# A change to a kernel

A Trainium2 kernel in Tile. Each change is traced through the code before it is run; then its result is given, and at the end why.

## The inputs

From the reference program:

~~~python
D_MODEL = 1024
BATCH = 1
SEQ = 1024
DEPTH = 1
DEC_BATCH = 8
DEC_SEQ = 1
PAST_LEN = 2048
PAGE_SIZE = 128
N_HEADS = 8
D_NOPE = 64
D_ROPE = 32
D_V = 64
Q_RANK = 384
KV_RANK = 256
ROPE_THETA = 10000.0
SM_SCALE = (D_NOPE + D_ROPE) ** -0.5
Q_BLOCK = 128
D_POOL = 512
POOL_WINDOWS = (2, 4, 8, 16)
N_POOL_GROUPS = len(POOL_WINDOWS)
POOL_GROUP = D_POOL // N_POOL_GROUPS
POOL_OUT_GROUP = D_MODEL // N_POOL_GROUPS
POOL_STATE = max(POOL_WINDOWS) - 1
D_FF = ((8 * D_MODEL // 3 + 255) // 256) * 256
IN_COLS = Q_RANK + KV_RANK + D_ROPE + D_POOL + 2 * D_MODEL
EPS = 1e-6
kernel_name = "mla_pool_parallel_gated_adaln_step"
_drawn_inputs = setup_inputs
def setup_inputs(seed: int = 0) -> dict:
    key = jax.random.key(seed)
    ks = iter(jax.random.split(key, 40))
    f32 = jnp.float32
    def nrm(shape, scale):
        return jax.random.normal(next(ks), shape, f32) * scale
    def gain(n):
        return 1.0 + 0.05 * jax.random.normal(next(ks), (DEPTH, n), f32)
    n_pages = PAST_LEN // PAGE_SIZE
    n_phys = (5 * DEC_BATCH * n_pages) // 4
    perm = jax.random.permutation(next(ks), n_phys)[: DEC_BATCH * n_pages]
    page_table = perm.reshape(DEC_BATCH, n_pages).astype(jnp.int32)
    return {
        "x_prompt": nrm((BATCH, SEQ, D_MODEL), 1.0),
        "x_sample": nrm((DEC_BATCH, DEC_SEQ, D_MODEL), 1.0),
        "cache_kv_latent": nrm((DEPTH, n_phys, PAGE_SIZE, KV_RANK), 1.0),
        "cache_k_rope": nrm((DEPTH, n_phys, PAGE_SIZE, D_ROPE), 1.0),
        "state_pool": nrm((DEPTH, DEC_BATCH, POOL_STATE, D_POOL), 1.0),
        "page_table": page_table,
        "c_prompt": nrm((BATCH, D_MODEL), 1.0),
        "c_sample": nrm((DEC_BATCH, D_MODEL), 1.0),
        "w_ada": nrm((DEPTH, D_MODEL, 6 * D_MODEL), D_MODEL ** -0.5),
        "b_ada": nrm((DEPTH, 6 * D_MODEL), 0.02),
        "g_norm1": gain(D_MODEL),
        "w_in": nrm((DEPTH, D_MODEL, IN_COLS), D_MODEL ** -0.5),
        "g_q_lat": gain(Q_RANK),
        "w_uq": nrm((DEPTH, Q_RANK, N_HEADS, D_NOPE + D_ROPE), Q_RANK ** -0.5),
        "g_kv_lat": gain(KV_RANK),
        "g_q_nope": gain(D_NOPE),
        "g_q_rope": gain(D_ROPE),
        "g_k_nope": gain(D_NOPE),
        "g_k_rope": gain(D_ROPE),
        "w_uk": nrm((DEPTH, KV_RANK, N_HEADS, D_NOPE), KV_RANK ** -0.5),
        "w_uv": nrm((DEPTH, KV_RANK, N_HEADS, D_V), KV_RANK ** -0.5),
        "w_attn_o": nrm((DEPTH, N_HEADS, D_V, D_MODEL), (N_HEADS * D_V) ** -0.5),
        "w_pool": nrm((DEPTH, N_POOL_GROUPS, POOL_GROUP, POOL_OUT_GROUP), POOL_GROUP ** -0.5),
        "s_pool": gain(D_MODEL),
        "w_out": nrm((DEPTH, D_MODEL, D_MODEL), D_MODEL ** -0.5),
        "g_norm2": gain(D_MODEL),
        "w_gu": nrm((DEPTH, D_MODEL, 2 * D_FF), D_MODEL ** -0.5),
        "w_down": nrm((DEPTH, D_FF, D_MODEL), D_FF ** -0.5),
    }
def setup_inputs(seed=0):
    import zlib
    import numpy as np
    out = dict(_drawn_inputs(seed))
    spreads = {}
    factors = {'cache_kv_latent': 4.802,
     'cache_k_rope': 8.0,
     'g_q_lat': 8.0,
     'g_q_nope': 8.0,
     'g_q_rope': 8.0,
     'g_k_nope': 8.0,
     's_pool': 3.064}
    for name, (base, spread) in spreads.items():
        noise = np.random.default_rng([zlib.crc32(name.encode()), seed]).standard_normal(out[name].shape)
        drawn = base * np.exp(spread * noise) if base else spread * noise
        out[name] = __import__('jax').numpy.asarray(drawn.astype(out[name].dtype))
    for name, factor in factors.items():
        out[name] = (out[name] * factor).astype(out[name].dtype)
    return out
~~~

## The kernel

This version passes the check below. Parts that the changes do not touch are left out, as marked.

~~~python
import numpy as np
from contextlib import ExitStack
import concourse.bacc as bacc
import concourse.bass as bass
import concourse.tile as tile
from concourse import mybir
from concourse.bass_utils import run_bass_kernel_spmd
F32 = mybir.dt.float32
F32R = mybir.dt.float32r
I32 = mybir.dt.int32
AF = mybir.ActivationFunctionType
ALU = mybir.AluOpType
AX = mybir.AxisListType
PSUM = bass.MemoryType.PSUM
DRAM = bass.MemoryType.DRAM
P = 128
DM = 1024
S = 1024
NB = 8
T = S + NB
C3 = T // 3
NCH = 3
H = 8
DN = 64
DR = 32
DH = DN + DR
QR = 384
KR = 256
NNAT = QR + KR + DR
DP = 512
FF = 2816
NF = FF // P
PAST = 2048
PG = 128
NPG = PAST // PG
NPHYS = 5 * NB * NPG // 4
EPS = 1e-6
# ... lines 38 to 44 stand in the diff
MB = max(BATCHES)
HB = 2
WNB = 3
# ... lines 48 to 61 stand in the diff
TKP, RPP, RPK = 1, 0, 0
PGB, LNB = 3, 4
PGN, RN = 2, 3
def _mm3(nc, out, sh, sl, mh, ml, first, last):
    nc.tensor.matmul(out, sh, mh, start=first, stop=False)
    nc.tensor.matmul(out, sh, ml, start=False, stop=False)
    nc.tensor.matmul(out, sl, mh, start=False, stop=last)
class _Urgent:
    def __init__(self, tc, mark):
        self.tc, self.mark = tc, mark
# ... lines 72 to 75 left out
class _K:
    def __init__(self, tc, I, O):
        self.tc, self.nc, self.I, self.O = tc, tc.nc, I, O
        self.ada_late = None
    def hi(self, eng, dst, src):
        nc = self.nc
        if eng == "a":
            nc.scalar.activation(dst, src, AF.Copy)
        elif eng == "p":
            nc.gpsimd.tensor_scalar(dst, src, 1.0, 0.0, ALU.mult, ALU.add)
        else:
            nc.vector.tensor_copy(dst, src)
    def split(self, dh, dl, src, eng="a", leng="v"):
        self.hi(eng, dh, src)
        e = self.nc.vector if leng == "v" else self.nc.gpsimd
        e.tensor_tensor(dl, src, dh.bitcast(F32), op=ALU.subtract)
    def weights(self, pool, src, kt, width, tag, eng="a", bufs=2, hbufs=None):
        nc = self.nc
        raw = pool.tile([P, kt, width], F32, name=tag + "_raw", tag=tag + "_raw", bufs=bufs)
        nc.sync.dma_start(raw, src)
        wh = pool.tile([P, kt, width], F32R, name=tag + "_hi", tag=tag + "_hi", bufs=hbufs or bufs)
        wl = pool.tile([P, kt, width], F32R, name=tag + "_lo", tag=tag + "_lo", bufs=hbufs or bufs)
        self.split(wh, wl, raw, eng)
        return wh, wl
    def dma(self, dst, src):
        with _Urgent(self.tc, self.mark):
            self.nc.sync.dma_start(dst, src)
    def gate_weights(self, src, head=None):
        w = self.wts[self.nraw % 2].tile([P, 8, P], F32, name="wraw")
        self.nraw += 1
        x = self.nc.sync.dma_start(w, src)
# ... lines 107 to 112 left out
    def ada_unit(self, i, pool, psp, ptag, g=None, dst=None):
        nc, I = self.nc, self.I
# ... lines 115 to 117 left out
        acc = psp.tile([P, 512], F32, name="ada_ps", tag=ptag)
        for kt in range(8):
# ... lines 120 to 123 left out
        self.ada_late = lambda: self.ada_sum(i, pool, acc, g, dst)
    def ada_pair(self, kt, pool, psp, hp):
        nc, I = self.nc, self.I
        acc = psp.tile([P, 512], F32, name="ada1", tag="tp")
        for n, i in enumerate((kt, 8 + kt)):
            if n:
                w = pool.tile([P, 8, P], F32, name="wada", bufs=WADA)
            else:
                w = hp.tile([P, T], F32, name=f"w{kt}", tag=f"hh{kt}")[:, :DM].rearrange("p (k m) -> p k m", k=8)
# ... lines 133 to 138 left out
        nc.scalar.activation(e, acc[:, 0:2 * P].rearrange("p (n c) -> p n c", n=2), AF.Copy)
        for n in range(2):
            nc.tensor.matmul(acc[:, 2 * P + 9 * n:2 * P + 9 * n + 9], e[:, n], self.esel, start=True, stop=True)
        acc = acc[:, 2 * P:2 * P + 18].rearrange("p (n c) -> p n c", n=2)
        nc.vector.tensor_tensor(self.mod[:, kt:kt + 9:8, :], acc,
                                self.bada[:, kt:kt + 9:8].unsqueeze(2).to_broadcast([P, 2, 9]), op=ALU.add)
        nc.vector.tensor_scalar(self.a1[:, kt], self.mod[:, 8 + kt], 1.0, self.gvec[:, 0, kt:kt + 1], ALU.add, ALU.mult)
# ... lines 146 to 150 left out
    def ada_sum(self, i, pool, acc, g, dst):
        nc = self.nc
        e = pool.tile([P, P], F32, name="ada_e", tag="ada_e", bufs=2)
        nc.scalar.activation(e, acc[:, 0:P], AF.Copy)
        nc.tensor.matmul(acc[:, P:P + 9], e, self.esel, start=True, stop=True)
        nc.vector.tensor_scalar(self.mod[:, i, :], acc[:, P:P + 9], self.bada[:, i:i + 1], None, ALU.add)
        if g is not None:
            nc.vector.tensor_scalar(dst, self.mod[:, i, :], 1.0, g, ALU.add, ALU.mult)
    def rope(self, eng, out, x, cc, ss, tmp, heads):
        cb = cc if heads is None else cc.unsqueeze(1).to_broadcast([P, heads, DR])
        if heads is None:
            s0, s1 = ss[:, 0:16], ss[:, 16:32]
        else:
            s0 = ss[:, 0:16].unsqueeze(1).to_broadcast([P, heads, 16])
            s1 = ss[:, 16:32].unsqueeze(1).to_broadcast([P, heads, 16])
        eng.tensor_tensor(tmp[..., 0:16], x[..., 16:32], s0, op=ALU.mult)
        eng.tensor_tensor(tmp[..., 16:32], x[..., 0:16], s1, op=ALU.mult)
        eng.tensor_tensor(out, x, cb, op=ALU.mult)
        eng.tensor_tensor(out, out, tmp, op=ALU.add)
    def build(self):
        tc, nc, I, O = self.tc, self.nc, self.I, self.O
        with ExitStack() as ctx:
            const = ctx.enter_context(tc.tile_pool(name="const", bufs=1))
            dram = ctx.enter_context(tc.tile_pool(name="dram", bufs=1, space=DRAM))
            self.dram = dram
# ... lines 176 to 182 left out
            self.eps = const.tile([P, 1], F32, name="eps")
            nc.vector.memset(self.eps, EPS)
            self.sT = const.tile([P, 8, 32], F32, name="sT")
            nc.vector.memset(self.sT, 0.0)
            nc.scalar.activation(self.sT[:, :, 0:9], cT, AF.Silu)
            self.mod = const.tile([P, 48, 9], F32, name="mod")
            self.a1 = const.tile([P, 8, 9], F32, name="a1")
            self.a2 = const.tile([P, 8, 9], F32, name="a2")
            self.ones = const.tile([P, P], F32, name="ones")
            nc.vector.memset(self.ones, 1.0)
            self.sga_d = dram.tile([8, P, T], F32, name="sga_d")
            self.gB_d = dram.tile([8, P, T], F32, name="gB_d")
# ... lines 195 to 199 left out
            self.o_d = dram.tile([4, P, T], F32, name="o_d")
            with ExitStack() as c:
                hp = c.enter_context(tc.tile_pool(name="hp", bufs=1, side="right"))
# ... lines 203 to 211 left out
    def front(self, hp, outer):
        tc, nc, I, O = self.tc, self.nc, self.I, self.O
        xs = [hp.tile([P, T], F32, name=f"x{kt}", tag=f"hl{kt}") for kt in range(8)]
        with ExitStack() as c:
            pst = c.enter_context(tc.tile_pool(name="ps1t", bufs=2, space=PSUM))
            self.ps = c.enter_context(tc.tile_pool(name="ps1", bufs=6, space=PSUM))
# ... lines 218 to 226 left out
            with tc.tile_pool(name="xp", bufs=1) as xp:
                tot = xp.tile([P, T], F32, name="rstd")
                for kt in range(8):
# ... lines 230 to 235 left out
                    else:
                        sq = xp.tile([P, T], F32, name="sq", bufs=2)
# ... lines 238 to 240 left out
                for kt in range(8):
                    self.ada_pair(kt, xp, pst, hp)
                    raw = xp.tile([P, NNAT], F32, name="wnraw", bufs=WNB)
# ... lines 244 to 246 left out
                sp = self.ps.tile([P, 16], F32, name="n1", tag="mm")
# ... lines 248 to 250 left out
                rs = xp.tile([P, 9], F32, name="rs1")
# ... lines 252 to 256 left out
                for i in range(NCH):
                    rb = self.ps.tile([P, 512], F32, name="rb", tag="mm")
                    c0, n = i * 512, min(512, T - i * 512)
# ... lines 260 to 270 left out
                for kt in range(8):
                    h, sh = xp.tile([P, S], F32, name="h", bufs=HB), self.mod[:, kt, 8:9]
                    nc.vector.scalar_tensor_tensor(h, xs[kt][:, NB:], self.a1[:, kt, 8:9], rstd[:, NB:], op0=ALU.mult,
                                                   op1=ALU.mult)
                    hh = hp.tile([P, T], F32R, name="hh", tag=f"hh{kt}")
                    hl = hp.tile([P, T], F32R, name="hl", tag=f"hl{kt}")
# ... lines 277 to 297 left out
                for k in range(3):
                    raw = xp.tile([P, 768], F32, name="wqraw", tag="wada", bufs=WADA)
                    nc.sync.dma_start(raw, I["w_uq"][k * P:(k + 1) * P])
                    self.split(wqh[:, k], wql[:, k], raw, "a", "p")
                for i, nm in enumerate(("w_uk", "w_uv")):
                    for k in range(2):
                        raw = xp.tile([P, 512], F32, name="wkraw", tag="wada", bufs=WADA)
                        nc.sync.dma_start(raw, I[nm][k * P:(k + 1) * P])
                        self.split(wkh[:, i, k], wkl[:, i, k], raw, "a", "p")
            self.wts = [outer.enter_context(tc.tile_pool(name="wtp0", bufs=1, side="right"))]
            self.natural(c, pst, gains, tabs, first, wqh, wql, wkh, wkl)
    def pair(self):
        return [self.ps.tile([P, 512], F32, name=n, tag="mm") for n in ("pa", "pb")]
    def latents(self, tt, pa, pb, kt):
        cols = slice(0, P) if tt == 8 else slice(NB + tt * P, NB + (tt + 1) * P)
        for w0, w1, acc in ((0, 384, pa[:, :384]), (384, 672, pb[:, :288])):
# ... lines 314 to 316 left out
        nc, I = self.nc, self.I
# ... lines 318 to 333 left out
    def natural(self, c, pst, gains, tabs, first, wqh, wql, wkh, wkl):
        tc, nc, I, O = self.tc, self.nc, self.I, self.O
        sm = c.enter_context(tc.tile_pool(name="qsm", bufs=4))
        npool = c.enter_context(tc.tile_pool(name="nat", bufs=2))
        wk = c.enter_context(tc.tile_pool(name="qwk", bufs=2))
        gql, gkv = gains[:, 0:384], gains[:, 384:640]
        gqk, (ccq, ssq_t, cck, ssk_t) = tabs
        def norms(tt, pa, pb):
# ... lines 342 to 347 left out
            rs = sm.tile([P, 3], F32, name="rs")
# ... lines 349 to 367 left out
        def heads(tt, ql, ck, kr):
# ... lines 369 to 383 left out
            sq = wk.tile([P, H, DH], F32, name="sqq", tag="junk", bufs=1)
# ... lines 385 to 439 left out
        for _ in range(n):
# ... lines 441 to 444 left out
        self.wts.append(c.enter_context(tc.tile_pool(name="wtp1", bufs=1, side="right")))
        wt = c.enter_context(tc.tile_pool(name="wtp", bufs=2, side="right"))
        self.nraw = self.nproj = 0
        gp = c.enter_context(tc.tile_pool(name="gp", bufs=1, side="right"))
        ev = c.enter_context(tc.tile_pool(name="ev", bufs=1, side="right"))
        ps = c.enter_context(tc.tile_pool(name="psg", bufs=2, space=PSUM))
        return gp, wt, ev, ps
    def proj(self, wpool, ps, src, tag="wt", head=None):
# ... lines 453 to 460 left out
            acc = ps.tile([P, 512], F32, name="pj", tag="pj")[:, :C3]
# ... lines 462 to 465 left out
        tc, nc, I, O = self.tc, self.nc, self.I, self.O
# ... lines 467 to 513 left out
            st = ev.tile([P, NB], F32, name="st")
# ... lines 515 to 526 left out
                    pb = ps.tile([P, 512], F32, name="pj", tag="pj")[:, :C3]
# ... lines 528 to 552 left out
    def attention(self):
        tc, nc, I, O = self.tc, self.nc, self.I, self.O
        with ExitStack() as c:
            wk = c.enter_context(tc.tile_pool(name="awk", bufs=2))
            sm = c.enter_context(tc.tile_pool(name="asm", bufs=4))
            c.enter_context(tc.tile_pool(name="gap", bufs=1)).tile([P, GAP], F32, name="gap") if GAP else None
# ... lines 559 to 565 left out
            def prep(h):
# ... lines 567 to 569 left out
                for n, c0 in enumerate((0, DH)):
                    for q4 in range(2):
# ... lines 572 to 574 left out
                        cs = slice(q4 * 512, q4 * 512 + 512)
# ... lines 576 to 579 left out
            def scores(h, G):
                qh, ql, kh, kl, v = heads[h]
                pn = wk.tile([P, 2, S], F32, name="pn")
                for i in range(2):
# ... lines 584 to 597 left out
                    two = len(scs) == 2
# ... lines 599 to 607 left out
            def values(h, G, pn):
# ... lines 609 to 636 left out
                last = None
                for kp in range(G + 1):
# ... lines 639 to 641 left out
                    last = cur
                mult(G, *last)
                ot = wk.tile([DN, 256], F32, name="ot")
# ... lines 645 to 661 left out
    def decode(self):
        tc, nc, I = self.tc, self.nc, self.I
        with ExitStack() as c:
            self.ap = c.enter_context(tc.tile_pool(name="dp", bufs=1))
            self.pg = c.enter_context(tc.tile_pool(name="dpg", bufs=2))
            self.sm = c.enter_context(tc.tile_pool(name="dsm", bufs=2))
            self.ak = c.enter_context(tc.tile_pool(name="dk", bufs=1))
            self.wk = c.enter_context(tc.tile_pool(name="dwk", bufs=2))
            self.psk = c.enter_context(tc.tile_pool(name="psk", bufs=3, space=PSUM))
            self.ps = c.enter_context(tc.tile_pool(name="psd", bufs=2, space=PSUM))
# ... lines 672 to 679 left out
            for n, g in enumerate(groups):
# ... lines 681 to 688 left out
                if n in lasts:
# ... lines 690 to 693 left out
                    left = [x for x in lasts if x > n]
# ... lines 695 to 698 left out
    def decode_setup(self):
        nc, I = self.nc, self.I
        ap, wk, sm, ps = self.ap, self.wk, self.sm, self.ps
# ... lines 702 to 711 left out
        raws = []
        for k in range(2):
            raw = self.wk.tile([P, 512], F32, name="wuraw", tag="dsq")
# ... lines 715 to 775 left out
    def load_pages(self, dst, src, regs):
        for i, r in enumerate(regs):
            self.page_dmas.append(self.nc.sync.dma_start(dst[:, i], src[bass.ds(r, 1)].rearrange("o p c -> p (o c)")))
    def page_group(self, b, t4):
        nc, I = self.nc, self.I
        wk, sm, ps, ap = self.wk, self.sm, self.ps, self.ap
        if t4 == 0:
            c0 = 520 if b % 2 else 256
            for w, q in ((self.wuh, self.qah), (self.wul, self.qal)):
                nc.scalar.activation(w[:, :, c0:c0 + H], q[:, b].bitcast(F32), AF.Copy)
# ... lines 786 to 792 left out
        self.group_dmas.append(None)
# ... lines 794 to 796 left out
        self.hi(KCE, kc, pg[:, :, KR:288])
        lat = []
        for i in range(0, 4, 2):
            lh = wk.tile([P, 2, KR], F32R, name="lh", bufs=4)
            ll = wk.tile([P, 2, KR], F32R, name="ll", bufs=4)
            self.split(lh, ll, pg[:, i:i + 2, 0:KR], "a", LATL[i // 2])
            lat.append((lh, ll))
        return (b, t4, kc, lat, self.nr, self.ssq)
    def group_scores(self, b, t4, kc, lat, nr, ssq):
        nc, wk, ps = self.nc, self.wk, self.ps
        j = b - self.first_of[b]
        def turn():
# ... lines 809 to 811 left out
            nc.scalar.activation(krT, tk[:, :P], AF.Copy)
            self.turned.append((krT, b, nr, j, t4))
        c0, ck, cq = (264, 0, 256) if b % 2 else (256, H, 0)
        for i in range(4):
# ... lines 816 to 821 left out
            sq = wk.tile([P, 2, 4, DN], F32, name="dsq")
            for half, (m0, n, o) in enumerate(((0, 256, 0), (c0, 264, ck))):
                kn = self.psk.tile([P, 512], F32, name="kn", tag="kn")
                for k in range(2):
                    s = slice(k * P, (k + 1) * P)
                    _mm3(nc, kn[:, :n], lh[:, i % 2, s], ll[:, i % 2, s], self.wuh[:, k, m0:m0 + n],
                         self.wul[:, k, m0:m0 + n], k == 0, k == 1)
                nc.scalar.activation(sq[:, half].rearrange("p h d -> p (h d)"), kn[:, o:o + 256], AF.Square)
            nc.scalar.activation(nr[:, 0, j, t], kn[:, cq:cq + H], AF.Copy)
            nc.vector.tensor_reduce(ssq[:, j, t], sq.rearrange("p a h d -> p (a h) d"), axis=AX.X, op=ALU.add)
# ... lines 832 to 838 left out
    def decode_batch(self, f, m, nr, ssq):
        nc, I = self.nc, self.I
        wk, sm, ps, ap = self.wk, self.sm, self.ps, self.ap
        self.ropes(0)
        ssq, nr = ssq[:, :m], nr[:, :, :m]
        nc.scalar.activation(ssq, ssq, AF.Sqrt, scale=1.0 / DN, bias=self.eps)
        nc.vector.reciprocal(ssq, ssq)
        S = ap.tile([P, MB, NPG + 1, H], F32, name="S")[:, :m]
# ... lines 847 to 850 left out
        nc.vector.tensor_tensor(body, body, nr[:, 1], op=ALU.add)
# ... lines 852 to 863 left out
        nc.vector.tensor_tensor(S, S, mb[:, :C].rearrange("p (a b) -> p a b", b=H).unsqueeze(2).to_broadcast(
            [P, m, NPG + 1, H]), op=ALU.subtract)
        p = S
        nc.scalar.activation(p, S, AF.Exp, scale=SM)
        acc = self.psa.tile([P, 512], F32, name="dacc", tag="da")
        W = KR + 1
        regs = []
        def rnd(t):
            ln = self.pg.tile([P, MB, W], F32, name="ln", bufs=LNB)
# ... lines 873 to 877 left out
            for j in range(m):
                nc.tensor.matmul(acc[32 * j:32 * j + 8, :W], p[:, j, t], ln[:, j], start=(t == 0), stop=False,
                                 tile_position=(0, 32 * j))
        def last():
            for j in range(m):
                ls = sm.tile([1, W], F32, name="lats", bufs=1)
                nc.vector.memset(ls[:, KR:W], 1.0)
                nc.sync.dma_start(ls[:, 0:KR], self.lat_s_d[f + j:f + j + 1])
                nc.tensor.matmul(acc[32 * j:32 * j + 8, :W], p[0:1, j, NPG], ls, start=False,
# ... lines 887 to 889 left out
            for j in range(m):
                rr = sm.tile([NB, 1], F32, name="drr")
                nc.vector.reciprocal(rr, acc[32 * j:32 * j + 8, KR:W])
# ... lines 893 to 897 left out
        return [(lambda t=t: rnd(t)) for t in range(NPG)] + [last]
    def decode_out(self):
        nc, I, ps, wk = self.nc, self.I, self.ps, self.wk
        wuv = self.pg.tile([P, 2, 512], F32, name="wuv", tag="pg", bufs=PGB)
        nc.sync.dma_start(wuv, I["w_uv"].rearrange("(k p) c -> p k c", p=P))
        o = ps.tile([P, 4, NB], F32, name="dout", tag="d")
        for h in range(H):
            r0 = (h % 2) * DN
            for k in range(2):
                nc.tensor.matmul(o[r0:r0 + DN, h // 2], wuv[:, k, h * DN:(h + 1) * DN], self.oL[:, k, :, h],
                                 start=(k == 0), stop=(k == 1), tile_position=(0, r0))
# ... lines 909 to 981 stand in the diff
            onesr = xw.tile([P, P], F32R, name="onesr", bufs=1)
# ... lines 983 to 1086 stand in the diff
    pos = np.concatenate([np.arange(S), np.full(P, PAST)]).astype(f)
    ang = (pos[:, None] * inv[None, :]).astype(f)
    tab = np.concatenate([np.cos(ang), np.sin(ang)], 1).astype(f)
    ropet = np.ascontiguousarray(tab.reshape(9, P, DR).transpose(1, 0, 2))
    esel = np.zeros((4, 32, 9), f)
    esel[:, np.arange(9), np.arange(9)] = 1
    icnt = np.zeros((4, 16), f)
    for g, w in enumerate(WINDOWS):
        icnt[g] = f(1.0) / np.minimum(np.arange(16) + 1, w).astype(f)
    icnt = np.ascontiguousarray(np.broadcast_to(icnt, (P, 4, 16)))
# ... lines 1097 to 1102 left out
def _layout(inp):
# ... lines 1104 to 1106 left out
    vec = lambda v: v.reshape(-1, P).T
# ... lines 1108 to 1111 left out
    d = {
        "xT": x.T.reshape(8, P, T),
        "cT": cc.T.reshape(8, P, 9).transpose(1, 0, 2),
# ... lines 1115 to 1126 left out
        "wo_t": _coltiles(a["w_attn_o"][0].reshape(H * DN, DM)),
        "wout_t": _coltiles(a["w_out"][0]),
        "wgu_t": _coltiles(a["w_gu"][0]),
        "wdn_t": _coltiles(a["w_down"][0]),
        "ptab": np.stack([a["page_table"].reshape(-1), np.concatenate(
            [a["page_table"][sum(BATCHES[:i]):sum(BATCHES[:i]) + n].T.reshape(-1) for i, n in enumerate(BATCHES)])])[None],
# ... lines 1133 to 1137 left out
_OUT = {
    "yT": [8, P, T],
# ... lines 1140 to 1146 left out
def _program(arrays):
    nc = bacc.Bacc("TRN2", target_bir_lowering=False, num_devices=1)
    I = {k: nc.dram_tensor(k, v.shape, mybir.dt.from_np(v.dtype), kind="ExternalInput").ap() for k, v in arrays.items()}
    O = {k: nc.dram_tensor("o_" + k, s, F32, kind="ExternalOutput").ap() for k, s in _OUT.items()}
    with tile.TileContext(nc, schedule_with_timeline_sim=True) as tc:
        _K(tc, I, O).build()
    return nc
def kernel(**inputs):
    arrays = _layout(inputs)
    nc = _program(arrays)
    res = run_bass_kernel_spmd(nc, [arrays], core_ids=[0]).results[0]
    o = {k: np.asarray(res["o_" + k]) for k in _OUT}
    y = o["yT"].reshape(DM, T).T
    return (np.ascontiguousarray(y[NB:])[None],
# ... lines 1161 to 1163 left out
            np.ascontiguousarray(o["ps_p"].reshape(DP, 15).T)[None, None],
# ... lines 1165 to 1167 left out
~~~

## The check

Each version is built for the chip and then run in the instruction-level simulator with its race detector on. The run must end, and the outputs must be finite and agree with the reference within bounds. A version can fail by a data race, a semaphore race, a deadlock, NaN or inf, wrong values, a read of memory that it has not written, or a refusal by the build. The simulator fills memory that was never written with NaN and refuses most reads of bytes that still belong to an earlier tile. Tile gives a tile its slot at its first write; tiles of one tag take their slots in the order in which the code first writes them, while other ready work may be reordered; a deadlock over slots is found when the kernel is built. The race detector takes semaphore waits and drains, with what follows from them, as order. Queue order serves between TensorE's matmuls and transposes, except in the row-tile case below; on another engine it does not order a compute instruction's write after an earlier compute instruction's read, whatever the distance. It also counts as data races, when nothing orders them, two engines on one PSUM bank and 32-partition quadrant, reads included; two matmuls from different row tiles of one tiling mode into one bank and quadrant; and two Pool instructions in which different Q7 cores both read or both write the same 16 partitions, the cores being counted from each operand's start partition. A wait on an engine's compute instruction covers its earlier compute instructions. Most reads of SBUF or PSUM bytes last written under another tensor's name are refused, padding included.

## Change 1, to the kernel above

~~~diff
--- before.py
+++ after.py
@@ -38,7 +38,9 @@
 SM = float(DH) ** -0.5
 WINDOWS = (2, 4, 8, 16)
 NEG = -1.0e30
-FPARTS = (6, 6, 5, 5)
+PARTS = (4, 4, 3)
+T2 = T // 2
+HC = T // 4
 PUMP = (0,)
 APUMP = (1,)
 BATCHES = (3, 3, 2)
@@ -48,14 +50,12 @@
 WADA = 5
 LATL = "vv"
 GWL = 'p'
-MTB = 4
 ADA = (0, 1, 1, 0)
 ORD = 2
 VL = "p"
 HOLD = (None,) * 20
 GAP = 0
-WOE = 'vppvppvp'
-FIN = ()
+WOE = 'pvppvppv'
 PLW = (4, 8)
 DLE = 'v'
 KCE = 'p'
@@ -909,73 +909,75 @@
         os = self.sm.tile([P, 4, NB], F32, name="dos")
         nc.vector.tensor_copy(os, o)
         nc.sync.dma_start(self.o_d[:, :, 0:NB].rearrange("a p c -> p a c"), os)
-    def gated_add(self, dst, acc, gt, j, res, i, pool):
-        nc = self.nc
-        s0 = NB if i == 0 else 0
-        nc.vector.scalar_tensor_tensor(dst[:, s0:], acc[:, s0:], gt[:, j, 8:9], res[:, s0:], op0=ALU.mult, op1=ALU.add)
-        if s0:
-            t = pool.tile([P, NB], F32, name="gas")
-            nc.vector.tensor_tensor(t, acc[:, :NB], gt[:, j, 0:8], op=ALU.mult)
-            nc.vector.tensor_tensor(dst[:, :NB], t, res[:, :NB], op=ALU.add)
     def back(self, c):
         tc, nc, I, O = self.tc, self.nc, self.I, self.O
-        pm = c.enter_context(tc.tile_pool(name="pm", bufs=2, space=PSUM))
-        ps = c.enter_context(tc.tile_pool(name="psb", bufs=6, space=PSUM))
-        mp = c.enter_context(tc.tile_pool(name="mp", bufs=1, side="right"))
-        xo = c.enter_context(tc.tile_pool(name="xo", bufs=1, side="right"))
+        M = c.enter_context(tc.tile_pool(name="M", bufs=1, side="right"))
         W = c.enter_context(tc.tile_pool(name="W", bufs=1))
-        fw = c.enter_context(tc.tile_pool(name="fw", bufs=2))
-        slot = lambda i, name: W.tile([P, T], F32R, name=name, tag=f"s{i}")
-        h2 = []
+        fw = c.enter_context(tc.tile_pool(name="fw", bufs=3))
+        sp = c.enter_context(tc.tile_pool(name="sp", bufs=1))
+        self.M, self.W, self.fw, self.sp = M, W, fw, sp
+        self.x1_d = self.dram.tile([8, P, T], F32, name="x1_d")
+        self.act_d = self.dram.tile([NF, P, T], F32, name="act_d")
+        m = lambda tag, name, dt=F32: M.tile([P, T2], dt, name=name, tag=tag)
+        self.m = m
+        seg = lambda ap, i: ap.rearrange("p (h n) -> p h n", h=2)[:, :, i * HC:(i + 1) * HC]
+        self.seg = seg
+        two = lambda t: t.rearrange("p (h n) -> p h n", h=2)
         with ExitStack() as r:
-            ev = r.enter_context(tc.tile_pool(name="evm", bufs=2, side="right"))
-            os = [xo.tile([P, 8, C3], F32R, name=f"o_{i}", tag=f"x{i}") for i in range(NCH)]
-            wlh = ev.tile([P, 8, P], F32R, name="wlh", bufs=1)
-            wll = ev.tile([P, 8, P], F32R, name="wll", bufs=1)
-            early = [mp.tile([P, C3], F32, name="ot", tag=t) for t in [f"{a}2_{j}" for j in (7, 6, 5, 4, 3) for a in ("ah", "al")][:9]]
-            tiles = lambda name, t: [[mp.tile([P, C3], F32, name=name, tag=f"{t}{i}_{j}") for j in range(8)]
-                                     for i in range(NCH)]
-            sa, part = tiles("sa2", "ah"), tiles("part", "al")
-            mh, ml = [[], [], []], [[], [], []]
+            pm = r.enter_context(tc.tile_pool(name="pm", bufs=2, space=PSUM))
+            ps = r.enter_context(tc.tile_pool(name="psb", bufs=3, space=PSUM))
+            xo = r.enter_context(tc.tile_pool(name="xo", bufs=1))
+            xw = r.enter_context(tc.tile_pool(name="xw", bufs=2))
+            os = [[None] * 4, [None] * 4]
+            six = [[m(f"c{i}_{8 + j}", "six") for j in range(8)] for i in range(2)]
+            wl = [[m(f"c1_{24 + 2 * n + q}", "wl", F32R) for q in range(2)] for n in range(2)]
+            sa, gb = [{}, {}], [{}, {}]
+            mh, ml = [[], []], [[], []]
             def heads(k, i):
-                ot = ev.tile([P, C3], F32, name="ot3") if k == 3 else early[k * NCH + i]
-                nc.sync.dma_start(ot, self.o_d[k][:, i * C3:(i + 1) * C3])
-                self.split(os[i][:, k], os[i][:, 4 + k], ot, "a")
-            def gated(i, j, acc):
-                t = ev.tile([P, C3], F32, name="mt", bufs=MTB)
-                nc.vector.scalar_tensor_tensor(t, sa[i][j], 1.0, acc, op0=ALU.add, op1=ALU.mult)
-                return t
+                ot = m(f"c1_{22 + i}" if k == 3 else f"c1_{16 + 2 * k + i}", "ot")
+                nc.sync.dma_start(two(ot), seg(self.o_d[k], i))
+                os[i][k] = [m(f"c0_{24 + 2 * i + n}" if k == 3 else f"c{i}_{2 * k + n}", "os", F32R) for n in range(2)]
+                self.split(*os[i][k], ot, "a")
+            def gates_in(i, j):
+                sa[i][j] = xo.tile([P, T2], F32, name="sa2", tag=f"x{j}") if i else m(f"c1_{16 + j}", "sa2")
+                gb[i][j] = m(f"c0_{16 + j}", "gb2")
+                nc.sync.dma_start(two(sa[i][j]), seg(self.sga_d[j], i))
+                nc.sync.dma_start(two(gb[i][j]), seg(self.gB_d[j], i))
             def rest(i, j):
-                if j == 0:
-                    heads(3, i)
-                acc = pm.tile([P, 512], F32, name="pm", tag="pm")[:, :C3]
-                _mm3(nc, acc, wlh[:, j], wll[:, j], os[i][:, 3], os[i][:, 7], True, True)
-                t = gated(i, j, acc)
-                (nc.vector if i == 0 and j in FIN else nc.gpsimd).tensor_tensor(t, part[i][j], t, op=ALU.add)
-                mh[i].append(mp.tile([P, C3], F32R, name="mh", tag=f"ah{i}_{j}"))
-                ml[i].append(mp.tile([P, C3], F32R, name="ml", tag=f"al{i}_{j}"))
+                t = sp.tile([P, T2], F32, name="mt", tag=f"s{j % 4}")
+                for h in range(2):
+                    cs = slice(h * HC, (h + 1) * HC)
+                    acc = pm.tile([P, 512], F32, name="pm", tag="pm")[:, :HC]
+                    w = [z[j // 4].rearrange("p (j n) -> p j n", n=T2 // 4)[:, j % 4, :P] for z in wl]
+                    _mm3(nc, acc, *w, os[i][3][0][:, cs], os[i][3][1][:, cs], True, True)
+                    nc.vector.tensor_tensor(t[:, cs], acc, six[i][j][:, cs], op=ALU.add)
+                nc.vector.scalar_tensor_tensor(t, sa[i][j], 1.0, t, op0=ALU.add, op1=ALU.mult)
+                nc.gpsimd.tensor_tensor(t, gb[i][j], t, op=ALU.add)
+                mh[i].append(m(f"c{i}_{j}", "mh", F32R))
+                ml[i].append(m(f"c{i}_{8 + j}", "ml", F32R))
                 self.split(mh[i][j], ml[i][j], t, "a")
-            with tc.tile_pool(name="wtm", bufs=2, side="right") as wt:
-                for k in range(3):
-                    for i in range(NCH):
-                        heads(k, i)
-                for j in range(8):
-                    raw = wt.tile([P, 4, P], F32, name="wo_raw")
-                    nc.sync.dma_start(raw, I["wo_t"][j])
-                    wh = wt.tile([P, 3, P], F32R, name="wo_hi")
-                    wl = wt.tile([P, 3, P], F32R, name="wo_lo")
-                    self.split(wh, wl, raw[:, 0:3], "a")
-                    self.split(wlh[:, j], wll[:, j], raw[:, 3], "a")
-                    for i in range(NCH):
-                        cs = slice(i * C3, (i + 1) * C3)
-                        nc.sync.dma_start(sa[i][j], self.sga_d[j][:, cs])
-                        nc.sync.dma_start(part[i][j], self.gB_d[j][:, cs])
-                        acc = pm.tile([P, 512], F32, name="pm", tag="pm")[:, :C3]
+            for k in range(3):
+                for i in range(2):
+                    heads(k, i)
+            for j in range(8):
+                raw = m(f"c0_{16 + j % 3}", "wo_raw")[:, :512].rearrange("p (k m) -> p k m", k=4)
+                nc.sync.dma_start(raw, I["wo_t"][j])
+                wh, wlo = (m(f"c0_{19 + 2 * (j % 2) + n}", "wo", F32R)[:, :384].rearrange("p (k m) -> p k m", k=3)
+                           for n in range(2))
+                self.split(wh, wlo, raw[:, 0:3], "a")
+                w = [z[j // 4].rearrange("p (j n) -> p j n", n=T2 // 4)[:, j % 4, :P] for z in wl]
+                self.split(*w, raw[:, 3], "a")
+                for i in range(2):
+                    for h in range(2):
+                        cs = slice(h * HC, (h + 1) * HC)
+                        acc = pm.tile([P, 512], F32, name="pm", tag="pm")[:, :HC]
                         for k in range(3):
-                            _mm3(nc, acc, wh[:, k], wl[:, k], os[i][:, k], os[i][:, 4 + k], k == 0, k == 2)
-                        t = gated(i, j, acc)
-                        nc.gpsimd.tensor_tensor(part[i][j], part[i][j], t, op=ALU.add)
-            xw = r.enter_context(tc.tile_pool(name="xw", bufs=2))
+                            _mm3(nc, acc, wh[:, k], wlo[:, k], os[i][k][0][:, cs], os[i][k][1][:, cs], k == 0, k == 2)
+                        nc.scalar.activation(six[i][j][:, cs], acc, AF.Copy)
+            for i in range(2):
+                heads(3, i)
+            for j in range(8):
+                gates_in(0, j)
             gt1, gt2 = self.mod[:, 16:24, :], self.mod[:, 40:48, :]
             sh2 = self.mod[:, 24:32, :]
             nc.vector.tensor_scalar(gt1, gt1, 0.5, None, ALU.mult)
@@ -983,104 +985,238 @@
             nc.scalar.activation(onesr, self.ones, AF.Copy)
             for j in range(8):
                 rest(0, j)
-            wo, x1 = [], []
-            for i in range(NCH):
-                cs = slice(i * C3, (i + 1) * C3)
-                st = ps.tile([P, 512], F32, name="st2", tag="mm")[:, :C3]
-                x1.append(xo.tile([P, 8, C3], F32, name=f"x1_{i}", tag=f"x{i}"))
+            self.comb = []
+            for i in range(2):
+                st = ps.tile([P, 2, 512], F32, name="st2", tag="mm")[:, :, :HC]
+                x1 = [xo.tile([P, T2], F32, name="x1b", tag=f"x{j}") if i else m(f"c1_{16 + j}", "x1a")
+                      for j in range(8)]
                 sqs = []
                 def stat(j):
-                    nc.tensor.matmul(st, onesr, sqs[j][0], start=(j == 0), stop=False)
-                    nc.tensor.matmul(st, onesr, sqs[j][1], start=False, stop=(j == 7))
+                    for h in range(2):
+                        for n in range(2):
+                            nc.tensor.matmul(st[:, h], onesr, sqs[j][n][:, h * HC:(h + 1) * HC],
+                                             start=(j == 0 and n == 0), stop=(j == 7 and n == 1))
                 for j in range(8):
+                    raw = fw.tile([P, 8, P], F32, name="fraw")
+                    nc.sync.dma_start(raw, I["wout_t"][j])
+                    wh, wlo = (W.tile([P, 8, P], F32R, name="wout", tag=f"w{3 + 2 * (j % 2) + n}") for n in range(2))
+                    self.split(wh, wlo, raw, "a", WOE[j])
                     if i == 0:
-                        raw = fw.tile([P, 8, P], F32, name="fraw")
-                        nc.sync.dma_start(raw, I["wout_t"][j])
-                        a, b = (slot(2 * j + n, f"wout{n}")[:, :DM].rearrange("p (k m) -> p k m", k=8) for n in range(2))
-                        self.split(a, b, raw, "a", WOE[j])
-                        wo.append((a, b))
-                    xr = xw.tile([P, C3], F32, name="xr")
-                    nc.sync.dma_start(xr, I["xT"][j][:, cs])
-                    acc = ps.tile([P, 512], F32, name="pj", tag="mm")[:, :C3]
-                    for k in range(8):
-                        _mm3(nc, acc, wo[j][0][:, k], wo[j][1][:, k], mh[i][k], ml[i][k], k == 0, k == 7)
-                    if i + 1 < NCH:
-                        rest(i + 1, j)
-                    self.gated_add(x1[i][:, j], acc, gt1, j, xr, i, xw)
-                    sq = xw.tile([P, C3], F32, name="sq2")
-                    nc.gpsimd.tensor_tensor(sq, x1[i][:, j], x1[i][:, j], op=ALU.mult)
-                    sqh = xw.tile([P, C3], F32R, name="sqh")
-                    sql = xw.tile([P, C3], F32R, name="sql")
+                        gates_in(1, j)
+                    xr = xw.tile([P, T2], F32, name="xr")
+                    nc.sync.dma_start(two(xr), seg(I["xT"][j], i))
+                    acc = ps.tile([P, 2, 512], F32, name="pj", tag="mm")[:, :, :HC]
+                    for h in range(2):
+                        cs = slice(h * HC, (h + 1) * HC)
+                        for k in range(8):
+                            _mm3(nc, acc[:, h], wh[:, k], wlo[:, k], mh[i][k][:, cs], ml[i][k][:, cs], k == 0, k == 7)
+                    if i == 0:
+                        rest(1, j)
+                    x = x1[j]
+                    nc.vector.scalar_tensor_tensor(two(x), acc, gt1[:, j, 8:9], two(xr), op0=ALU.mult, op1=ALU.add)
+                    if i == 0:
+                        t = xw.tile([P, NB], F32, name="gas")
+                        nc.vector.tensor_tensor(t, acc[:, 0, :NB], gt1[:, j, 0:8], op=ALU.mult)
+                        nc.vector.tensor_tensor(x[:, :NB], t, xr[:, :NB], op=ALU.add)
+                    nc.sync.dma_start(seg(self.x1_d[j], i), two(x))
+                    sq = xw.tile([P, T2], F32, name="sq2", bufs=1)
+                    nc.scalar.activation(sq, x, AF.Square)
+                    sqh = xw.tile([P, T2], F32R, name="sqh")
+                    sql = xw.tile([P, T2], F32R, name="sql")
                     self.split(sqh, sql, sq, "a")
                     sqs.append((sqh, sql))
                     if j:
                         stat(j - 1)
                 stat(7)
-                rs = xw.tile([P, C3], F32, name="rstd2", bufs=1)
-                nc.scalar.activation(rs, st, AF.Sqrt, scale=1.0 / DM, bias=self.eps)
+                rs = xw.tile([P, T2], F32, name="rstd2", bufs=1)
+                nc.scalar.activation(two(rs), st, AF.Sqrt, scale=1.0 / DM, bias=self.eps)
                 nc.vector.reciprocal(rs, rs)
-                hh, hl = [], []
-                s0 = NB if i == 0 else 0
                 for j in range(8):
-                    t = xw.tile([P, C3], F32, name="t2")
-                    nc.vector.tensor_tensor(t, x1[i][:, j], rs, op=ALU.mult)
-                    nc.gpsimd.tensor_scalar(t[:, s0:], t[:, s0:], self.a2[:, j, 8:9], sh2[:, j, 8:9], ALU.mult, ALU.add)
-                    if s0:
-                        nc.vector.tensor_tensor(t[:, :NB], t[:, :NB], self.a2[:, j, 0:8], op=ALU.mult)
-                        nc.vector.tensor_tensor(t[:, :NB], t[:, :NB], sh2[:, j, 0:8], op=ALU.add)
-                    hh.append(mp.tile([P, C3], F32R, name="h2h", tag=f"ah{i}_{j}"))
-                    hl.append(mp.tile([P, C3], F32R, name="h2l", tag=f"al{i}_{j}"))
-                    self.split(hh[j], hl[j], t, "a")
-                h2.append((hh, hl))
-        self.feed_forward(c, ps, slot, fw, x1, h2, gt2)
-    def feed_forward(self, c, ps, slot, fw, x1, h2, gt2):
+                    x = x1[j]
+                    nc.vector.tensor_tensor(x, x, rs, op=ALU.mult)
+                    if i == 0:
+                        ts = xw.tile([P, NB], F32, name="gas")
+                        nc.vector.tensor_tensor(ts, x[:, :NB], self.a2[:, j, 0:8], op=ALU.mult)
+                    nc.scalar.activation(x, x, AF.Identity, scale=self.a2[:, j, 8:9], bias=sh2[:, j, 8:9])
+                    if i == 0:
+                        nc.vector.tensor_tensor(x[:, :NB], ts, sh2[:, j, 0:8], op=ALU.add)
+                cm = self.combos(i, 4)
+                for r2 in range(2):
+                    self.combine(cm, r2, [(x1[4 * r2 + 2 * q], x1[4 * r2 + 2 * q + 1]) for q in range(2)])
+                self.comb.append(cm)
+        self.feed_forward(c, gt2)
+    def combos(self, i, n):
+        return [[[self.m(f"c{i}_{14 * r + 2 * o + hl}", "cmb", F32R).rearrange("p (q n) -> p q n", q=2)
+                  for r in range((n + 1) // 2)] for hl in range(2)] for o in range(7)]
+    def combine(self, cm, r, pairs):
+        nc = self.nc
+        n = len(pairs)
+        b = [[z[:, 0:HC] for z in p] + [z[:, HC:T2] for z in p] for p in pairs]
+        T1, T2_, T3, T4 = (self.sp.tile([P, T2], F32, name="tcm", tag=f"s{k}").rearrange("p (q n) -> p q n", q=2)
+                           for k in range(4))
+        for q, (b11, b21, b12, b22) in enumerate(b):
+            nc.vector.tensor_tensor(T1[:, q], b12, b11, op=ALU.subtract)
+            nc.gpsimd.tensor_tensor(T3[:, q], b22, b12, op=ALU.subtract)
+            nc.vector.tensor_tensor(T2_[:, q], b22, T1[:, q], op=ALU.subtract)
+            nc.gpsimd.tensor_tensor(T4[:, q], b21, T2_[:, q], op=ALU.subtract)
+        for o, src in enumerate((0, 1, T2_, T3, T1, 3, T4)):
+            hi, lo = (cm[o][hl][r] for hl in range(2))
+            if isinstance(src, int):
+                for q in range(n):
+                    self.split(hi[:, q], lo[:, q], b[q][src], "a")
+            else:
+                self.split(hi[:, :n], lo[:, :n], src[:, :n], "a")
+    def left(self, a11, a12, a21, a22, n):
+        nc = self.nc
+        s1, s2, s3, s4 = (self.sp.tile([P, T2], F32, name="scm", tag=f"s{k}")[:, :n * P].rearrange(
+            "p (k m) -> p k m", k=n) for k in range(4))
+        nc.gpsimd.tensor_tensor(s1, a21, a22, op=ALU.add)
+        nc.gpsimd.tensor_tensor(s2, s1, a11, op=ALU.subtract)
+        nc.gpsimd.tensor_tensor(s3, a11, a21, op=ALU.subtract)
+        nc.gpsimd.tensor_tensor(s4, a12, s2, op=ALU.subtract)
+        out = []
+        for o, src in enumerate((a11, a12, s2, s3, s1, s4, a22)):
+            w = self.W.tile([P, 8, P], F32R, name="wst", tag=f"w{o}")
+            self.split(w[:, 0:n], w[:, 4:4 + n], src, "a")
+            out.append((w[:, 0:n], w[:, 4:4 + n]))
+        return out
+    def product(self, acc, o, w, cm, n, more=False):
+        nc = self.nc
+        kw = dict(skip_group_check=True) if more else {}
+        for q in range(n):
+            (sh, sl), mh, ml = w[o], cm[o][0][q // 2][:, q % 2], cm[o][1][q // 2][:, q % 2]
+            nc.tensor.matmul(acc, sh[:, q], mh, start=(q == 0 and not more), stop=False, **kw)
+            nc.tensor.matmul(acc, sh[:, q], ml, start=False, stop=False, **kw)
+            nc.tensor.matmul(acc, sl[:, q], mh, start=False, stop=(q == n - 1), **kw)
+    def feed_forward(self, c, gt2):
         tc, nc, I, O = self.tc, self.nc, self.I, self.O
-        fa = c.enter_context(tc.tile_pool(name="fa", bufs=1))
-        ev = c.enter_context(tc.tile_pool(name="ffe", bufs=2))
-        self.nw = 0
-        def wload(src, kt):
-            raw = fw.tile([P, 8, P], F32, name="fraw")
-            nc.sync.dma_start(raw[:, :kt], src)
-            i = 2 * (self.nw % 4)
-            self.nw += 1
-            a, b = (slot(i + n, f"fw{n}")[:, :kt * P].rearrange("p (k m) -> p k m", k=kt) for n in range(2))
-            self.split(a, b, raw[:, :kt], "a")
-            return a, b
+        ps = c.enter_context(tc.tile_pool(name="psf", bufs=8, space=PSUM))
+        bank = lambda name: ps.tile([P, 512], F32, name=name, tag="f")[:, :HC]
+        with tc.tile_pool(name="ffe", bufs=2) as ev:
+            t = lambda name: ev.tile([P, HC], F32, name=name)
+            for f in range(NF):
+                raws = []
+                for n in range(2):
+                    raw = self.fw.tile([P, 8, P], F32, name="fraw")
+                    nc.sync.dma_start(raw, I["wgu_t"][n * NF + f])
+                    raws.append(raw)
+                w = self.left(raws[0][:, 0::2], raws[0][:, 1::2], raws[1][:, 0::2], raws[1][:, 1::2], 4)
+                run = lambda acc, o, i, more=False: self.product(acc, o, w, self.comb[i], 4, more)
+                b, p1, u2, u4, c11, sg, act, d, u22 = ([None, None] for _ in range(9))
+                for i in range(2):
+                    b[i] = bank("fb")
+                    run(b[i], 0, i)
+                    p1[i] = t("p1")
+                    nc.scalar.activation(p1[i], b[i], AF.Copy)
+                for i in range(2):
+                    a = bank("fa")
+                    run(a, 1, i)
+                    c11[i] = t("c11")
+                    nc.vector.tensor_tensor(c11[i], a, p1[i], op=ALU.add)
+                for i in range(2):
+                    run(b[i], 2, i, True)
+                    u2[i] = t("u2")
+                    nc.scalar.activation(u2[i], b[i], AF.Copy)
+                for i in range(2):
+                    d[i] = bank("fd")
+                    run(d[i], 3, i)
+                    nc.scalar.activation(c11[i], c11[i], AF.Silu)
+                for i in range(2):
+                    run(b[i], 4, i, True)
+                    u4[i] = t("u4")
+                    nc.scalar.activation(u4[i], b[i], AF.Copy)
+                    u22[i] = t("u22")
+                    nc.vector.tensor_tensor(u22[i], d[i], u4[i], op=ALU.add)
+                for i in range(2):
+                    run(b[i], 5, i, True)
+                    sg[i] = t("sg")
+                    nc.scalar.activation(sg[i], b[i], AF.Silu)
+                    act[i] = ev.tile([P, T2], F32, name="act")
+                    nc.gpsimd.tensor_tensor(act[i][:, HC:], sg[i], u22[i], op=ALU.mult)
+                for i in range(2):
+                    run(d[i], 6, i, True)
+                    nc.vector.tensor_tensor(u2[i], d[i], u2[i], op=ALU.add)
+                    nc.gpsimd.tensor_tensor(act[i][:, :HC], c11[i], u2[i], op=ALU.mult)
+                    nc.sync.dma_start(self.seg(self.act_d[f], i), act[i].rearrange("p (h n) -> p h n", h=2))
+        xp = c.enter_context(tc.tile_pool(name="xp2", bufs=1))
+        xs = []
+        for j in (0, 4, 1, 5, 2, 6, 3, 7):
+            x = xp.tile([P, T], F32, name="xacc", tag=f"xa{j}")
+            nc.sync.dma_start(x, self.x1_d[j])
+            xs.append((j, x))
+        xs = [x for _, x in sorted(xs, key=lambda z: z[0])]
+        smp = xp.tile([P, 8, NB], F32, name="smp")
+        nc.vector.memset(smp, 0.0)
+        def add(mt, i, h, acc):
+            c0 = h * T2 + i * HC
+            s0 = NB if c0 == 0 else 0
+            x = xs[mt][:, c0 + s0:c0 + HC]
+            nc.vector.scalar_tensor_tensor(x, acc[:, s0:], gt2[:, mt, 8:9], x, op0=ALU.mult, op1=ALU.add)
+            if s0:
+                nc.vector.tensor_tensor(smp[:, mt], acc[:, :NB], smp[:, mt], op=ALU.add)
+        def out(mt, i, h):
+            c0 = h * T2 + i * HC
+            if c0 == 0:
+                x = xs[mt][:, :NB]
+                nc.vector.tensor_tensor(smp[:, mt], smp[:, mt], gt2[:, mt, 0:8], op=ALU.mult)
+                nc.vector.tensor_tensor(x, x, smp[:, mt], op=ALU.add)
+            nc.sync.dma_start(O["yT"][mt][:, c0:c0 + HC], xs[mt][:, c0:c0 + HC])
         f0 = 0
-        for pi, n in enumerate(FPARTS):
-            act = []
-            for q in range(n):
-                f = f0 + q
-                ws = [wload(I["wgu_t"][f], 8), wload(I["wgu_t"][NF + f], 8)]
-                if q < 4:
-                    a, b = slot(8 + 2 * q, "acth"), slot(9 + 2 * q, "actl")
-                else:
-                    a = fa.tile([P, T], F32R, name=f"acth{q}")
-                    b = fa.tile([P, T], F32R, name=f"actl{q}")
-                act.append((a, b))
-                for i in range(NCH):
-                    cs = slice(i * C3, (i + 1) * C3)
-                    accs = []
-                    for wh, wl in ws:
-                        acc = ps.tile([P, 512], F32, name="pj", tag="mm")[:, :C3]
-                        for k in range(8):
-                            _mm3(nc, acc, wh[:, k], wl[:, k], h2[i][0][k], h2[i][1][k], k == 0, k == 7)
-                        accs.append(acc)
-                    s = ev.tile([P, C3], F32, name="silu")
-                    nc.scalar.activation(s, accs[0], AF.Silu)
-                    nc.vector.tensor_tensor(s, s, accs[1], op=ALU.mult)
-                    self.split(a[:, cs], b[:, cs], s, "a")
-            for j in range(8):
-                wh, wl = wload(I["wdn_t"][j][:, f0:f0 + n], n)
-                for i in range(NCH):
-                    cs = slice(i * C3, (i + 1) * C3)
-                    acc = ps.tile([P, 512], F32, name="pj", tag="mm")[:, :C3]
-                    for q in range(n):
-                        _mm3(nc, acc, wh[:, q], wl[:, q], act[q][0][:, cs], act[q][1][:, cs], q == 0, q == n - 1)
-                    self.gated_add(x1[i][:, j], acc, gt2, j, x1[i][:, j], i, ev)
-                    if pi == len(FPARTS) - 1:
-                        nc.sync.dma_start(O["yT"][j][:, cs], x1[i][:, j])
-            f0 += n
+        for part, n in enumerate(PARTS):
+            cms = [self.combos(i, n) for i in range(2)]
+            for r in range((n + 1) // 2):
+                for i in range(2):
+                    pairs = []
+                    for q in range(2 * r, min(n, 2 * r + 2)):
+                        z = xp.tile([P, 2, T2], F32, name="actr")
+                        for k in range(2):
+                            nc.sync.dma_start(z[:, k].rearrange("p (h n) -> p h n", h=2),
+                                              self.seg(self.act_d[f0 + 2 * q + k], i))
+                        pairs.append((z[:, 0], z[:, 1]))
+                    self.combine(cms[i], r, pairs)
+            for j in range(4):
+                raws = []
+                for k in range(2):
+                    raw = self.fw.tile([P, 8, P], F32, name="fraw")[:, :2 * n]
+                    nc.sync.dma_start(raw, I["wdn_t"][j + 4 * k][:, f0:f0 + 2 * n])
+                    raws.append(raw)
+                w = self.left(raws[0][:, 0::2], raws[0][:, 1::2], raws[1][:, 0::2], raws[1][:, 1::2], n)
+                run = lambda acc, o, i, more=False: self.product(acc, o, w, cms[i], n, more)
+                last = part == len(PARTS) - 1
+                b, d = [None, None], [None, None]
+                for i in range(2):
+                    b[i] = bank("fb")
+                    run(b[i], 0, i)
+                    add(j, i, 0, b[i])
+                for i in range(2):
+                    a = bank("fa")
+                    run(a, 1, i)
+                    add(j, i, 0, a)
+                    if last:
+                        out(j, i, 0)
+                for i in range(2):
+                    run(b[i], 2, i, True)
+                    add(j + 4, i, 0, b[i])
+                for i in range(2):
+                    d[i] = bank("fd")
+                    run(d[i], 3, i)
+                    add(j + 4, i, 1, d[i])
+                for i in range(2):
+                    run(b[i], 4, i, True)
+                    add(j + 4, i, 1, b[i])
+                    if last:
+                        out(j + 4, i, 1)
+                for i in range(2):
+                    run(b[i], 5, i, True)
+                    add(j, i, 1, b[i])
+                    if last:
+                        out(j, i, 1)
+                for i in range(2):
+                    run(d[i], 6, i, True)
+                    add(j + 4, i, 0, d[i])
+                    if last:
+                        out(j + 4, i, 0)
+            f0 += 2 * n
 def _tables():
     f = np.float32
     inv = (f(1.0) / (f(10000.0) ** (np.arange(0, DR, 2, dtype=f) / f(DR)))).astype(f)
~~~

### Trace

1. Inventory, in diff order.
 - Constants: `PARTS=(4,4,3)`, T2=516, HC=258. FPARTS, MTB and FIN go, and WOE changes.
 - `back`: pool M (tags c0_0..27 and c1_0..27, 2064 B each), W (w0..w6), fw with 3 bufs, sp (s0..s3), DRAM tiles x1_d and act_d. PSUM is pm (2 banks) and psb (3 tiles of 2 banks).
 - Output projection: halves i=0,1, each made of two 258-column segments; `x1` is normalised in place.
 - New `combos`, `combine`, `left`, `product`: a seven-product 2x2 block scheme.
 - `feed_forward`: psf (8 banks), accumulators resumed after being read, activations through act_d, then pool xp2 with `actr` in one buffer.

2. Algebra. `left` gives s1=a21+a22, s2=s1-a11, s3=a11-a21, s4=a12-s2. `combine` gives T1=b12-b11, T2=b22-T1, T3=b22-b12, T4=b21-T2. The products in order are a11·b11, a12·b21, s2·T2, s3·T3, s1·T1, s4·b22, a22·T4.
 Gate/up: c11=P0+P1. Then b=P0+P2 is saved in u2, and b+P4 in u4. `u22`=P3+u4 is C22, b+P5 is C12, and (P3+P6)+u2 is C21. `act[:, HC:]`=silu(C12)·C22 and `act[:, :HC]`=silu(C11)·C21. All four match the 2x2 product.

3. Down. P0 and P1 go to (j,0). b=P0+P2 goes to (j+4,0), d=P3 to (j+4,1), b+P4 to (j+4,1), b+P5 to (j,1), d=P3+P6 to (j+4,0). Thus C22=P3+P0+P2+P4 and C21=P0+P2+P3+P6, both right. Each `out` follows the last add to its segment. PARTS covers 2·11=22=NF chunks; f0 takes 0, 8, 16.

4. Columns. `seg` selects h·516+i·258, which is `c0` in `add`. Samples occupy columns 0..7, hence i=0, h=0. `smp` is zeroed, summed from the five raw contributions' share for that segment, scaled by gt2 and added once in `out`. The normalisation keeps `ts` before the ACTIVATE overwrites x. These close correctly.

5. Is resumed accumulation sound? `start=(q == 0 and not more)` clears the bits only on the first product; later products use start=False. Each accumulator is a whole-bank tile, so no other group's start clears its bits. The Trainium skill's PSUM page says a write without `first_mm` adds where the bit is set, and allows a synchronised read of a partial sum. The matmul that resumes writes what ACT or DVE read, and Tile orders that. `skip_group_check=True` is passed to the builder; its acceptance is not visible in the printed code, so nothing is charged to it.

6. PSUM space and banks: pm 2 + psb 3·2 = 8. Both close with `r` before psf's 8. `st[:, h]` starts at h·512 floats, so each half has its own bank, and `start=(j == 0 and n == 0)` once per h is right. In psb, st and two rotating pj tiles fit 3 slots. One f needs six of the 8 psf banks.

7. Slots in M, run by hand. c0_0: os[0][0] hi, then mh[0][0] after all k<3 matmuls, then combos(0) after half 0's projections. c0_8: six[0][0], ml[0][0], combos. c0_16: wo_raw for j=0,3,6, gb[0][0], gb[1][0] (after `rest(0,0)`), combos. c0_24..27: os[i][3], read last by `rest(1,7)`, which precedes combos(0). c1_16: ot, sa[0][0], x1a[0], combos(1). c1_22 and c1_23: ot for k=3, then sa[0][6..7]. c1_24..27: wl, read last by `rest(1,7)`. In each chain every reader precedes the next first write in code. xo x{j} goes from sa[1][j] to x1b[j], likewise.

8. Does wl read gaps? 516=4·129; only `[:, j % 4, :P]` is written and read. The 129th column is untouched. For n=3, the second combine has one pair, writes `[:, :1]`, and `product` reads q=2 at tile 1, index 0. No unwritten read appears.

9. `actr` has bufs=1, yet `pairs` holds two tiles before `combine`. Does z1's DMA wait forever for z0? z0's readers are the q=0 T operations, and the q=0 splits for sources 0, 1 and 3. None reads z1, and their hi/lo slices are separate halves of tiles already assignable. In code order DVE meets T1[:,1] (needing z1) before the z0 splits, so strict order would block. But `T1[:, 1]` is not ready, and ready work may be taken first; z0's splits can go ahead, z0 is released, and z1 loads. Only the order among actr's own first writes is fixed. The T-tile splits read T, not z, so they do not hold z0. The cycle needs an edge that is absent; this remains the tightest place.

10. Other rotations. fw holds two raws in 3 bufs. W has one buffer per product, so the next f waits for the previous f, without reverse dependency. ffe has two buffers for i=0,1. xw sqh/sql hold j-1 and j in two. sp tags are written in call order by mt, tcm and scm.

11. Operands. Every GpSimd operand is SBUF. DVE instructions take one PSUM tensor each (`a` with p1, `d` with u4, `acc` with x). Matmul outputs are 258 columns. The start partitions are all 0, so Pool cores keep their own partitions. F32R operands are all written as F32R by `split`.

12. DRAM and in-place. x1_d is stored from x1 before `x*rs` overwrites it; the write after read is a tracked dependency. x1_d and act_d are read back after all their segment writes, also tracked as tiles.

13. Space. M 115584 + W 28672 + fw 12288 + sp 8256 = 164800. With xo 16512 and xw about 17088 it is 198400. With xp2 (33024+256+4128) it is 202208, about 1 KB more with 32-byte padding. The previous version's peak for these pools was 66048+33024+66048+8192+16448+15712=205472, which fitted beside the same constants. The new peak is lower.

14. Precision. The hi/lo three-product form is kept; the extra sums enlarge rounding only by small factors. The bounds are not printed, so nothing more can be concluded.

15. Weighing: no data race, stale read or wrong algebra was found. The riskiest new access is the second `actr` load into the single slot, closed because z0's readers in `combine` need nothing from z1. The forecast is a pass, with residual doubt on that slot and on the builder's handling of resumed groups.

Verdict before the run: it passes the check (chance of passing: 76 in 100).

### Result

The version passed the check. It also gave the right result on a Trainium2 chip.

## Why change 1 passed

A near version deadlocked:

~~~text
DeadlockException: Deadlock detected!
Tile wout_12157 (needed by I-12159, InstActivation from kernel.py::83) is waiting for a slot of tag 'w3' of pool 'W' (bufs=1); all of that tag's slots are held by wout_11969.
Tile fraw_12434 (needed by I-12435, InstDMACopy from kernel.py::1001) is waiting for a slot of tag 'fraw' (without tag= or offset=, a tile's tag is its name) of pool 'fw' (bufs=3); all of that tag's slots are held by fraw_12155, fraw_12248, fraw_12341.
Tile wout_12250 (needed by I-12252, InstActivation from kernel.py::83) is waiting for a slot of tag 'w5' of pool 'W' (bufs=1); all of that tag's slots are held by wout_12064.
[cut]
~~~

From that version to this one:

~~~diff
--- before.py
+++ after.py
@@ -945,6 +945,4 @@
                 nc.sync.dma_start(two(gb[i][j]), seg(self.gB_d[j], i))
             def rest(i, j):
-                if j == 0:
-                    heads(3, i)
                 t = sp.tile([P, T2], F32, name="mt", tag=f"s{j % 4}")
                 for h in range(2):
@@ -977,4 +975,6 @@
                             _mm3(nc, acc, wh[:, k], wlo[:, k], os[i][k][0][:, cs], os[i][k][1][:, cs], k == 0, k == 2)
                         nc.scalar.activation(six[i][j][:, cs], acc, AF.Copy)
+            for i in range(2):
+                heads(3, i)
             for j in range(8):
                 gates_in(0, j)
~~~

The tightest place is the slot shared through tags `c1_22` and `c1_23`. `heads(3, i)` first writes `m(f"c1_{22 + i}" ..., "ot")`, and `gates_in(0, 6)` and `gates_in(0, 7)` then put `sa[0][6]` and `sa[0][7]` there. In the passing code `heads(3, i)` stands before the `gates_in(0, j)` loop, so `ot` is loaded, split and freed first.

In the near version `heads(3, 0)` ran inside `rest(0, 0)`, after that loop. `ot` then needed `c1_22`, held by `sa[0][6]`, whose reader is `rest(0, 6)`. That reader needs an accumulator made from `os[0][3]`, which is split from the waiting `ot`. The cycle is closed, and no reordering opens it, because tiles of one tag are first written in code order.

The printed message shows the likely consequence: without `mh` the projection matmuls cannot finish, so `wout_11969` and `wout_12064` keep `w3` and `w5`, and three `fraw` tiles fill `fw`. The cut message does not print the `c1_22` wait; the link comes from the two differing hunks. The deciding rule, a slot given at first write in code order, is the stated rule of the check.

The trace in hindsight. The forecast was right. Step 7 decided it: "ot for k=3, then sa[0][6..7]" is the order that the near version reversed. The trace recorded that chain without singling it out; step 9 called the single `actr` slot the tightest place and step 15 the riskiest access, and the printed part of the near message names no `actr` wait.

Step 4 is false in "five raw contributions' share". The first segment of each `mt` gets two adds per part (P0 and P1, or b after P2 and d after P6), so six over `PARTS`. Step 11 is false in "all written as F32R by `split`": `onesr` is F32R and is written by `nc.scalar.activation(onesr, self.ones, AF.Copy)`.

The result settles the doubts of step 5 on `skip_group_check=True`, step 9 on `actr`, and step 14 on precision. Step 13's old and new byte sums recount exactly. Steps 5 and 14 rested on builder behaviour and bounds that are not printed.

To carry over. When a change reuses one single-buffer tag for several short-lived tiles, list the first writes of that tag in code order. Check that no later tile in the list is needed to produce what the earlier tile's last reader waits for.
